# Forward pass of a transformer network with several kinds of attention

A Trainium2 kernel in Tile, and a series of changes to it. Each change is traced through the code, then its result is given.

The kernel runs a whole network on 1024 tokens in two halves of 512 columns, and most products are three matmuls over high and low `F32R` parts, made as `split` makes them. Python generators emit the instructions: `weave` and `mix` interleave a main generator with a fill or background one, so the order of `next` calls is the program order from which dependencies are taken. Weights stream through tags `wraw` (two slots), `wh` and `wl` (three slots each). PSUM is eight banks: one `mm`, one `op`, four `sc` and two `tp` tiles. During attention, `heads_attend` emits score rows, `head` advances `mla_next` or `prep64` for the following head, and `g_fill` supplies `g_ckv` and the output projections in between.

## The inputs

The reference program's inputs, by name, type and shape:

~~~text
x: float32 [1, 1024, 1024]
mem: float32 [1, 256, 1024]
norm_mix: float32 [1, 1024]
w_in: float32 [1, 1024, 1956]
q_norm: float32 [1, 256]
w_uq: float32 [1, 256, 384]
kv_norm: float32 [1, 128]
w_ukv: float32 [1, 128, 768]
f_bias: float32 [1, 4]
rel_bias: float32 [1, 4, 192]
out_norm: float32 [1, 1024]
w_o: float32 [1, 1024, 1024]
norm_cross: float32 [1, 1024]
norm_mem: float32 [1, 1024]
w_cq: float32 [1, 1024, 512]
w_ckv: float32 [1, 1024, 1024]
w_co: float32 [1, 512, 1024]
norm_ffn: float32 [1, 1024]
w_gu: float32 [1, 1024, 5632]
w_down: float32 [1, 2816, 1024]
final_norm: float32 [1024]
c_2: float32 [1, 1024]
norm_g_2: float32 [2, 1024]
ada_w_2: float32 [2, 1024, 3072]
ada_b_2: float32 [2, 3072]
a_w_in_2: float32 [1, 1024, 4096]
a_w_group_2: float32 [1, 4, 512, 512]
a_scale_2: float32 [1, 2048]
a_w_out_2: float32 [1, 2048, 1024]
kv_norm_g_2: float32 [1024]
kv_ada_w_2: float32 [1024, 2048]
kv_ada_b_2: float32 [2048]
w_kv_2: float32 [1024, 256]
b_w_in_2: float32 [1, 1024, 2048]
b_sinks_2: float32 [1, 16]
b_w_out_2: float32 [1, 1024, 1024]
rel_bias_2: float32 [32, 16]
final_g_2: float32 [1024]
~~~

## The kernel

This version passes the check below. Parts that the changes do not touch are left out, as marked.

~~~python
from contextlib import ExitStack
import concourse.bass as bass
import concourse.tile as tile
from concourse import mybir
from concourse._compat import with_exitstack
F32 = mybir.dt.float32
F32R = mybir.dt.float32r
BF16 = mybir.dt.bfloat16
AF = mybir.ActivationFunctionType
ALU = mybir.AluOpType
AX = mybir.AxisListType
PSUM = bass.MemoryType.PSUM
DRAM = bass.MemoryType.DRAM
S = 1024
HW = 512
EPS = 1e-6
NEG = -1e30
VCOLS = {}
_o = 0
for _n, _w in (
    ("norm_mix", 8), ("q_norm", 2), ("kv_norm", 1), ("out_norm", 8), ("norm_cross", 8),
    ("norm_mem", 8), ("norm_ffn", 8), ("final_norm", 8), ("c_2", 8), ("norm_g_2", 16),
# ... lines 23 to 27 left out
NVEC = _o
def run(*gens):
    for g in gens:
        for _ in g:
            pass
def chain(*gens):
    for g in gens:
        yield from g
def weave(main, fill=None, rate=0.0, bg=(), every=1):
    credit, n = 0.0, 0
    bg = list(bg)
    for t in main:
        yield t
        credit = min(credit + t * rate, 4.0)
        while fill is not None and credit > 0:
            try:
                u = next(fill)
            except StopIteration:
                fill = None
                break
            if u is None:
                break
            credit -= u
            yield u
        n += 1
        if n % every == 0:
            for g in list(bg):
                try:
                    next(g)
                except StopIteration:
                    bg.remove(g)
    for g in bg:
        run(g)
def mix(main, bg, every=1):
    for n, t in enumerate(main, 1):
        yield t
        if n % every == 0:
            next(bg, None)
@with_exitstack
def tile_net(ctx: ExitStack, tc: tile.TileContext, I: dict, out: bass.AP, dbg=None):
    nc = tc.nc
    V, A, G, T = nc.vector, nc.scalar, nc.gpsimd, nc.tensor
    def dump(name, ap):
        if dbg is not None and name in dbg:
            nc.sync.dma_start(out=dbg[name], in_=ap)
    cst = ctx.enter_context(tc.tile_pool(name="cst", bufs=1))
    tmpp = ctx.enter_context(tc.tile_pool(name="tmpp", bufs=5))
    smp = ctx.enter_context(tc.tile_pool(name="smp", bufs=24))
    wp = ctx.enter_context(tc.tile_pool(name="wp", bufs=3))
    dr = ctx.enter_context(tc.tile_pool(name="dr", bufs=1, space=DRAM))
    ps_mm = ctx.enter_context(tc.tile_pool(name="ps_mm", bufs=1, space=PSUM))
    ps_op = ctx.enter_context(tc.tile_pool(name="ps_op", bufs=1, space=PSUM))
    ps_sc = ctx.enter_context(tc.tile_pool(name="ps_sc", bufs=4, space=PSUM))
    ps_tp = ctx.enter_context(tc.tile_pool(name="ps_tp", bufs=2, space=PSUM))
    def tmp(name="tmp"):
        return tmpp.tile([128, 528], F32, tag="tmp", name=name)
    def mmtile(name="mm"):
        return ps_mm.tile([128, HW], F32, tag="mm", name=name)
    turn = [0]
    def wide(name="wd"):
        turn[0] += 1
        return sctile(name) if turn[0] % 5 else mmtile(name)
    def optile(name="op"):
        return ps_op.tile([128, HW], F32, tag="op", name=name)
    def sctile(name="sc"):
        return ps_sc.tile([128, HW], F32, tag="sc", name=name)
    def tptile(name="tp"):
        return ps_tp.tile([128, HW], F32, tag="tp", name=name)
    def small(w=8, name="sm"):
        return smp.tile([128, 8], F32, tag="sm", name=name)[:, :w]
    def hs(hf):
        return slice(hf * HW, (hf + 1) * HW)
    wlist, widx, wraw, wtile = [], {}, {}, {}
    wpos = [0, 0]
    def plan(key, src, n=1024):
        widx[key] = len(wlist)
        wlist.append((key, src, n))
    def load_w(upto):
        while wpos[0] < min(upto, len(wlist)):
            key, src, n = wlist[wpos[0]]
            raw = wp.tile([128, 1024], F32, tag="wraw", name="wraw", bufs=2)
# ... lines 109 to 112 left out
    def split_w(upto):
        while wpos[1] < min(upto, len(wlist)):
# ... lines 115 to 117 left out
            wh = wp.tile([128, 1024], F32R, tag="wh", name="wh")
            wl = wp.tile([128, 1024], F32R, tag="wl", name="wl")
# ... lines 120 to 127 left out
    def getw(key):
        split_w(widx[key] + 1)
        return wtile[key]
    def ahead(key):
        split_w(widx[key] + 3)
# ... lines 133 to 152 left out
    NCH = 11
    def plan_down(c, e=0):
        for jj in range(2):
            plan(("down", 2 * c + jj, e), I["w_down"][2 * c + jj])
# ... lines 157 to 181 left out
    NPART = 3
# ... lines 183 to 189 left out
    def split(h, l, src):
        A.activation(out=h, in_=src, func=AF.Copy)
        V.tensor_tensor(out=l, in0=src, in1=h.bitcast(F32), op=ALU.subtract)
    table = [None]
    def act_set(name):
        if table[0] != name:
            A.preload_act_table_set(name)
            table[0] = name
    LOGEXP, EXPTANH, SILU = "natural_log_exp_and_others", "exp_and_others", "silu_and_others"
    def gcopy(out, src):
        G.tensor_scalar(out=out, in0=src.bitcast(F32), scalar1=1.0, scalar2=1.0, op0=ALU.mult, op1=ALU.mult)
    def mm3(ps, wh, wl, xh, xl, start, stop):
        T.matmul(ps, lhsT=wh, rhs=xh, start=start, stop=False)
        T.matmul(ps, lhsT=wl, rhs=xh, start=False, stop=False)
        T.matmul(ps, lhsT=wh, rhs=xl, start=False, stop=stop)
    ident = cst.tile([128, 128], F32, name="ident")
    nc.sync.dma_start(out=ident, in_=I["k_ident"])
    vec = cst.tile([128, NVEC], F32, name="vec")
    nc.sync.dma_start(out=vec, in_=I["vec"])
    ones = cst.tile([128, 128], F32, name="ones")
    V.memset(ones, 1.0)
    identb = cst.tile([128, 128], BF16, name="identb")
    V.tensor_copy(out=identb, in_=ident)
    ada = cst.tile([128, 64], F32, name="ada")
    def vc(name, i=0, n=1):
        o, w = VCOLS[name]
        return vec[:, o + i:o + i + n]
    class Norm:
        def __init__(self, n, width=HW, eng=None, scale=None):
            self.n, self.width, self.eng, self.acc = n, width, eng or V, None
            self.scale = scale
        def add(self, a, i=0):
            kw = {} if self.scale is None else {"scale": self.scale(i)}
            if self.acc is None:
                self.acc = tmpp.tile([128, HW], F32, tag="acc", name="acc", bufs=3)[:, :self.width]
# ... lines 225 to 229 left out
        def total(self):
            n = self.width // 128
            ps = wide("ssq")[:, :n]
            for j in range(n):
                T.matmul(ps[:, j:j + 1], lhsT=self.acc[:, j * 128:(j + 1) * 128], rhs=ones[:, 0:1], start=True, stop=True)
            return ps
        def rstd(self):
            return spread(rsqrt(self.total(), self.n))
        def per_token(self, cols, rows):
            r = rsqrt(self.total(), self.n)
            V.tensor_copy(out=cols, in_=r)
            spread(r, rows)
# ... lines 242 to 253 left out
    def spread(r, o=None):
# ... lines 255 to 259 left out
        if o is None:
            o = tmpp.tile([128, HW], F32, tag="rs", name="rs", bufs=2)[:, :w]
# ... lines 262 to 272 left out
    def g_apply(aps, r, gains, X, shifts=None, k0=0):
        for i, a in enumerate(aps):
            apply_norm(a, r, gains(i), X[0][:, k0 + i, :], X[1][:, k0 + i, :], None if shifts is None else shifts(i))
            yield 0.0
    def order(nf, tail=2):
        o = []
        for f in range(max(nf - tail, 0)):
            o += [(f, 0), (f, 1)]
        t = list(range(max(nf - tail, 0), nf))
        return o + [(f, 0) for f in t] + [(f, 1) for f in t]
    def g_dense(wsel, seq, kt, X, evac, ps_of=None, k0=0, first=None):
        first = first or (lambda f: wsel(f)[0])
        for f, hf in seq:
            key, off = wsel(f)
            wh, wl = getw(key)
            ps = (ps_of or wide)()
            Xh, Xl = X[hf]
            for k in range(kt):
                sl = slice(off + k * 128, off + (k + 1) * 128)
                mm3(ps, wh[:, sl], wl[:, sl], Xh[:, k0 + k, :], Xl[:, k0 + k, :], k == 0, k == kt - 1)
                if k == kt - 1:
                    evac(f, hf, ps)
                if k == min(1, kt - 1):
                    ahead(first(f))
                yield 0.65
    d_ck = dr.tile([128, 4, 256], F32, name="d_ck")
    d_cv = dr.tile([128, 4, 256], F32, name="d_cv")
    d_qk = dr.tile([8, 128, S], F32, name="d_qk")
    d_v = dr.tile([8, 128, 512], F32, name="d_v")
    d_bc = dr.tile([4, 128, 384], F32, name="d_bc")
    d_bs = dr.tile([16, 128, 384], F32, name="d_bs")
    d_o = dr.tile([8, 128, S], F32, name="d_o")
    d_x = dr.tile([128, 8, S], F32, name="d_x")
    d_y1 = dr.tile([128, 8, S], F32, name="d_y1")
    lfst, fixst, yast, keepst, memst, xist = [ExitStack() for _ in range(6)]
    lfp = lfst.enter_context(tc.tile_pool(name="lfp", bufs=1, side="right"))
    lf = lfp.tile([96, S], F32, name="lf")
    afix = fixst.enter_context(tc.tile_pool(name="afix", bufs=1, side="right"))
    bct = afix.tile([128, 4, 256], F32, name="bct")
    on33 = afix.tile([33, 128], F32R, name="on33")
    maskb = afix.tile([128, 3, 128], BF16, name="maskb")
    yap = yast.enter_context(tc.tile_pool(name="yap", bufs=1, side="right"))
    ya = yap.tile([128, 4, S], F32, name="ya")
    keep = keepst.enter_context(tc.tile_pool(name="keep", bufs=1))
    cqh = keep.tile([128, 2, S], F32R, name="cqh")
    cql = keep.tile([128, 2, S], F32R, name="cql")
    ckh = keep.tile([128, S], F32R, name="ckh")
    ckl = keep.tile([128, S], F32R, name="ckl")
    kpe = keep.tile([96, S], F32, name="kpe")
    rope = keep.tile([128, S], F32, name="rope")
    mp = memst.enter_context(tc.tile_pool(name="mp", bufs=1))
    mh = mp.tile([128, 8, 256], F32R, name="mh")
    ml = mp.tile([128, 8, 256], F32R, name="ml")
    rm = mp.tile([128, 256], F32, name="rm")
    rmt = mp.tile([128, 2], F32, name="rmt")
    xp = xist.enter_context(tc.tile_pool(name="xin", bufs=1))
    X = [(xp.tile([128, 8, HW], F32R, name=f"xih{hf}"), xp.tile([128, 8, HW], F32R, name=f"xil{hf}"))
         for hf in range(2)]
    rx = xp.tile([128, S], F32, name="rx")
    rxt = xp.tile([128, 8], F32, name="rxt")
    cq = ya
    def g_raw(src, n, gain, h, l, nm, cols, rows):
        w = HW // n
        for q in range(8 // n):
            t = ring.tile([128, n, w], F32, tag="ring", name="ring", bufs=RING)
            nc.sync.dma_start(out=t, in_=src(q))
            for e in range(n):
                k = q * n + e
                A.activation(out=h[:, k, :], in_=t[:, e, :], func=AF.Copy, scale=vc(gain, k))
                V.scalar_tensor_tensor(out=l[:, k, :], in0=t[:, e, :], scalar=vc(gain, k), in1=h[:, k, :].bitcast(F32),
                                       op0=ALU.mult, op1=ALU.subtract)
                nm.add(t[:, e, :])
            yield 0.0
        nm.per_token(cols, rows)
        yield 0.0
    def g_x(hf):
        yield from g_raw(lambda q: I["xT"][:, q:q + 1, hs(hf)], 1, "norm_mix", *X[hf], Norm(1024, eng=G),
                         rxt[:, 4 * hf:4 * hf + 4], rx[:, hs(hf)])
        V.tensor_tensor(out=rope[0:64, hs(hf)], in0=rope[0:64, hs(hf)], in1=rx[0:64, hs(hf)], op=ALU.mult)
        yield 0.0
    def evac_in(f, hf, ps):
        if f == 0:
            V.tensor_tensor(out=kpe[64:96, hs(hf)], in0=ps[0:32], in1=rope[0:32, hs(hf)], op=ALU.mult)
# ... lines 356 to 367 left out
    def g_latent_norm():
        for hf in range(2):
# ... lines 370 to 374 left out
            yield 0.0
            yield from g_apply([cq[:, k, hs(hf)] for k in range(2)], r, lambda i: vc("q_norm", i),
                               (cqh[:, :, hs(hf)], cql[:, :, hs(hf)]))
            nm = Norm(128)
# ... lines 379 to 384 left out
    def g_setup(pool):
        mk = pool.tile([128, 3, 128], F32, name="mk")
        nc.sync.dma_start(out=mk, in_=I["k_masks"])
        oh = pool.tile([96, 2, 384], F32, name="oh")
        nc.sync.dma_start(out=oh, in_=I["k_ohc"])
        rb = pool.tile([96, 2, 4], F32, name="rb")
        nc.sync.dma_start(out=rb, in_=I["rel_bias"])
        z33 = pool.tile([33, 128], F32, name="z33")
# ... lines 393 to 410 left out
        bv = pool.tile([4, 384], F32, name="bv")
# ... lines 412 to 427 left out
    def g_in_v(b):
        w = [getw(("in_v", b, 0)), getw(("in_v", b, 1))]
        for st in range(8):
# ... lines 431 to 444 left out
            nc.sync.dma_start(out=d_v[st, :, b * 256:(b + 1) * 256], in_=t[:, :256])
    def inw(f):
        return ("in", f), 0
    RING = 4
    load_w(1)
    with tc.tile_pool(name="ring", bufs=1) as ring:
        in0 = lambda f: ("in", 0)
        gx = chain(g_x(0), g_x(1))
        nc.sync.dma_start(out=rope, in_=I["k_rope"])
        gd = [g_dense(inw, [(f, 0)], 8, X, evac_in, first=in0) for f in range(3)]
        for k in range(8):
            for _ in range(1 if k < 7 else 3):
                next(gx)
            for g in gd:
                next(g)
        run(*gd)
        gd = g_dense(inw, [(f, 1) for f in range(3)], 8, X, evac_in, first=in0)
        for k in range(7):
            next(gx)
            next(gd)
        run(gx, gd)
        gm = g_raw(lambda q: I["memT"][:, 2 * q:2 * q + 2], 2, "norm_mem", mh, ml, Norm(1024, 256, eng=G), rmt, rm)
        run(weave(g_dense(inw, [(3, 0), (3, 1)], 8, X, evac_in), bg=[gm], every=2))
    seq = [(f, hf) for f in range(4, 12) for hf in range(2)]
    with tc.tile_pool(name="aset", bufs=1) as aset:
        run(weave(g_dense(inw, seq[:4], 8, X, evac_in), bg=[g_setup(aset)]))
    run(weave(g_dense(inw, seq[4:], 8, X, evac_in), bg=[g_latent_norm()], every=4))
    run(g_in_v(0), g_in_v(1))
    xist.close()
# ... lines 474 to 494 left out
    def softmax_scale(n, sm, p, K):
        if n == 2:
            V.tensor_tensor(out=sm[:, 0:1], in0=sm[:, 0:1], in1=sm[:, 1:2], op=ALU.add)
        V.reciprocal(out=sm[:, 0:1], in_=sm[:, 0:1])
        G.tensor_scalar(out=p[:, :K], in0=p[:, :K], scalar1=sm[:, 0:1], scalar2=1.0, op0=ALU.mult, op1=ALU.mult)
    def g_attend(pool, rows, scores, maxes, exps, norm, items_after, live_max, head=None, ptb=2):
        groups, tpend, ppend, pmax, pexp = [], None, None, None, None
        r, u, live = 0, 0, 0
        while r < len(rows) or groups or tpend or ppend or pmax or pexp:
# ... lines 504 to 506 left out
            if tpend is not None:
                c, g, tp, w = tpend
                ph = pool.tile([128, 512], F32R, tag="pth", name="pth", bufs=ptb)
                pl = pool.tile([128, 512], F32R, tag="ptl", name="ptl", bufs=ptb)
                split(ph[:, :w], pl[:, :w], tp[:, :w])
                tpend, ppend = None, (c, g, ph, pl)
            if pmax is not None:
# ... lines 514 to 516 left out
                if it is not None:
                    n, items, get, done = it
                    c = {"get": get, "done": done, "left": sum(len(x[2]) for x in items), "first": True}
                    gs, cur, cnt = [], [], 0
                    for x in items:
# ... lines 522 to 551 left out
            if ppend is not None:
                c, g, ph, pl = ppend
                ppend = None
                if c["first"]:
                    c["ps"] = c["get"]()
                ps, t = c["ps"], 0.0
                for (blks, col, mms), o in g:
                    n = len(blks) * 128
                    for lhsT, which in mms:
                        m = lhsT.shape[-1]
                        c["left"] -= 1
                        T.matmul(ps[:m, col:col + n], lhsT=lhsT, rhs=(ph, pl)[which][:, o * 128:o * 128 + n],
                                 start=c["first"], stop=c["left"] == 0)
                        c["first"] = False
                        t += max(0.107, n / 2.4e3)
                if c["left"] == 0:
# ... lines 568 to 571 left out
    def heads_attend(pool, heads, scale_of, scores, items_of, out_of, prep, late, live_max=4):
        tiles, bg = {}, [None, None]
        def g_scores(row):
            segs, K, j0, t = scores(*row)
            return (segs, K, j0), t
        def maxes(row, handle):
            return handle + (softmax_max(handle[0], scale_of(row[0])),)
        def exps(row, st):
            segs, K, j0, nm = st
            p = pool.tile([128, S], F32, tag="p", name="p", bufs=live_max)
            tiles[row] = (p, j0)
            return len(segs), softmax_exp(segs, scale_of(row[0]), nm, p), p, K
        def items_after(row):
            h, b = row
            if b % 2 == 0:
                return None
            i = b // 2
            return (2, items_of(h, i, tiles.pop((h, b - 1)), tiles.pop((h, b))), optile, lambda ps: out_of(h, i, ps))
        def head(row, before):
            h, b = row
            if before:
                if b == 0 and bg[1] is not None:
                    run(bg[1])
                    bg[1] = None
                if row == (3, 0):
                    late()
                return
            if b == 1 and bg[0] != h:
                bg[0] = h
                n = heads.index(h) + 1
                bg[1] = prep(heads[n]) if n < len(heads) else None
            if bg[1] is not None:
                next(bg[1], None)
                next(bg[1], None)
        return g_attend(pool, [(h, b) for h in heads for b in range(8)], g_scores, maxes, exps,
                        lambda row, st: softmax_scale(*st), items_after, live_max, head)
    def fold(dst, ps, odd, w):
        a, b = (slice(64, 128), slice(0, 64)) if odd else (slice(0, 64), slice(64, 128))
        t = tmp("fold")
        A.activation(out=t[a, :w], in_=ps[b, :w], func=AF.Copy)
        V.tensor_tensor(out=dst, in0=ps[a, :w], in1=t[a, :w], op=ALU.add)
    ysst = ExitStack()
    yb, yc = ya[:, 0:2, :], ya[:, 2:4, :]
    with tc.tile_pool(name="at", bufs=1, side="right") as at:
        def qk(name):
            return at.tile([128, S], F32R, tag="qk", name=name, bufs=8)
        def vtile(name):
            return at.tile([128, 8, 128], F32R, tag="v", name=name, bufs=4)
# ... lines 620 to 624 left out
        def mla_v(h):
            vh, vl = mv[h] = vtile("vh"), vtile("vl")
            sl = slice(256 + h * 128, 256 + h * 128 + 128)
            for c in range(2):
                ps = mmtile()
                for j in range(4):
                    tk = slice((4 * c + j) * 128, (4 * c + j) * 128 + 128)
                    o = ps[:, j * 128:j * 128 + 128]
                    T.matmul(o, lhsT=ckh[:, tk], rhs=wvh[:, sl], start=True, stop=False)
                    T.matmul(o, lhsT=ckl[:, tk], rhs=wvh[:, sl], start=False, stop=False)
                    T.matmul(o, lhsT=ckh[:, tk], rhs=wvl[:, sl], start=False, stop=True)
                split(vh[:, 4 * c:4 * c + 4, :].rearrange("p a b -> p (a b)"),
                      vl[:, 4 * c:4 * c + 4, :].rearrange("p a b -> p (a b)"), ps)
                yield 0.0
        def mla_k(h):
# ... lines 640 to 642 left out
            yield 0.0
            sl = slice(h * 64, h * 64 + 64)
            for hf in range(2):
                ps = mmtile()
                mm3(ps[0:64], wkh[:, sl], wkl[:, sl], ckh[:, hs(hf)], ckl[:, hs(hf)], True, True)
                split(kh[0:64, hs(hf)], kl[0:64, hs(hf)], ps[0:64])
                yield 0.0
        def mla_q(h):
            qh, ql = mq[h] = qk("qh"), qk("ql")
            for hf in range(2):
                ps = mmtile()
                for k in range(2):
                    sl = slice((h * 2 + k) * 128, (h * 2 + k) * 128 + 128)
                    mm3(ps, wqh[:, sl], wql[:, sl], cqh[:, k, hs(hf)], cql[:, k, hs(hf)], k == 0, k == 1)
                qf = tmp("qf")
                A.activation(out=qf[0:64, :HW], in_=ps[0:64], func=AF.Copy)
                V.tensor_tensor(out=qf[64:96, :HW], in0=ps[64:96], in1=rope[64:96, hs(hf)], op=ALU.mult)
                t = tmp("rt")
                V.tensor_tensor(out=t[64:96, :HW], in0=ps[96:128], in1=rope[96:128, hs(hf)], op=ALU.mult)
                G.tensor_tensor(out=qf[64:96, :HW], in0=qf[64:96, :HW], in1=t[64:96, :HW], op=ALU.add)
                yield 0.0
                A.activation(out=qh[0:96, hs(hf)], in_=qf[0:96, :HW], func=AF.Copy)
                G.tensor_tensor(out=ql[0:96, hs(hf)], in0=qf[0:96, :HW], in1=qh[0:96, hs(hf)].bitcast(F32), op=ALU.subtract)
                yield 0.0
        def mla_scores(h, b):
            (qh, ql), (kh, kl) = mq[h], mk_[h]
            K = 128 * (b + 1)
            qs = slice(b * 128, b * 128 + 128)
            segs, t = [], 0.0
            for o in range(0, K, 512):
                w = min(512, K - o)
                ps = sctile()[:, :w]
                T.matmul(ps, lhsT=qh[0:96, qs], rhs=kh[0:96, o:o + w], start=True, stop=False)
                T.matmul(ps, lhsT=ql[0:96, qs], rhs=kh[0:96, o:o + w], start=False, stop=False)
# ... lines 677 to 696 left out
        def mla_out(h, i, ops):
            A.activation(out=ya[:, h, i * 256:(i + 1) * 256], in_=ops[:, :256], func=AF.Copy)
        def mla_next(h):
            yield from mla_k(h)
            yield from mla_q(h)
            yield from mla_v(h)
        def g_ckv():
            for f in range(8):
                wh, wl = getw(("ckv", f))
                ps = mmtile()[:, :256]
                for st in range(1 if f < 4 else 2):
                    for k in range(8):
                        sl = slice(k * 128, (k + 1) * 128)
                        if f < 4:
                            mm3(ps, wh[:, sl], wl[:, sl], mh[:, k, :], ml[:, k, :], k == 0, k == 7)
                        else:
                            tk = slice(st * 128, st * 128 + 128)
                            mm3(ps[:, tk], mh[:, k, tk], ml[:, k, tk], wh[:, sl], wl[:, sl], k == 0, k == 7)
                t = tmp("ckev")
                if f < 4:
                    V.tensor_tensor(out=t[:, :256], in0=ps, in1=rm, op=ALU.mult)
                    nc.sync.dma_start(out=d_ck[:, f, :], in_=t[:, :256])
                else:
                    for st in range(2):
                        tk = slice(st * 128, st * 128 + 128)
                        A.activation(out=t[:, tk], in_=ps[:, tk], func=AF.Copy, scale=rmt[:, st:st + 1])
                    nc.sync.dma_start(out=d_cv[:, f - 4, :], in_=t[:, :256])
                yield 2.6
        def ysplit():
            return [(ysp[0].tile([128, 4, HW], F32R, tag=f"Yh{hf}", name="Yh"),
                     ysp[0].tile([128, 4, HW], F32R, tag=f"Yl{hf}", name="Yl")) for hf in range(2)]
        def g_ynorm(src, nk, k0, Y):
            for hf in range(2):
# ... lines 730 to 734 left out
                yield 0.0
                yield from g_apply([src[:, k, hs(hf)] for k in range(nk)], r, lambda i: vc("out_norm", k0 + i), Y[hf])
        def g_wo(key, nf, kt, seq, src, dst, Y):
            t = {}
            def load(i):
                if i < len(seq):
                    f, hf = seq[i]
                    t[seq[i]] = tmpp.tile([128, HW], F32, tag="acc", name="xt", bufs=3)
                    nc.sync.dma_start(out=t[seq[i]], in_=src[:, f, hs(hf)])
            load(0)
            def evac(f, hf, ps):
                load(seq.index((f, hf)) + 1)
                x_ = t.pop((f, hf))
                V.tensor_tensor(out=x_, in0=x_, in1=ps, op=ALU.add)
                nc.sync.dma_start(out=dst[:, f, hs(hf)], in_=x_)
            yield from g_dense(lambda f: ((key, f // nf), (f % nf) * kt * 128), seq, kt, Y, evac, mmtile)
        fhf = [(f, hf) for f in range(8) for hf in range(2)]
        ops64 = {}
        def prep64(h):
            g = h - 4
            c0, r0 = g // 4 * 4 + g % 4 // 2, 64 * (g % 2)
            n = at.tile([128, S], F32, tag="qk", name="n", bufs=8)
# ... lines 757 to 791 left out
        def fox_scores(h, b):
            K = 128 * (b + 1)
# ... lines 794 to 796 left out
            for o in range(0, K, 512):
                w = min(512, K - o)
                ps = sctile()[:, :w]
                more = [(on33, c[:, o:o + w], slice(0, w))]
                if o + w == K:
# ... lines 802 to 821 left out
        def out64(h, i, ops):
            r0 = 64 * (h % 2)
            fold((yb if h < 8 else yc)[r0:r0 + 64, h % 4 // 2, i * 256:(i + 1) * 256], ops, h % 2, 256)
            done64[0] += 1
        def chk_scores(h, b):
            j0 = max(0, b - 4)
            K = 128 * (b + 1 - j0)
            qs = slice(b * 128, b * 128 + 128)
            wa = 128 * min(2, b + 1)
            psa = sctile()[:, :wa]
            t = scores64(psa, h, qs, slice((b + 1) * 128 - wa, (b + 1) * 128))
            segs = [(psa, K - wa, bct[:, h % 4, 256 - wa:256])]
            if K > wa:
                wb = K - wa
                psb = sctile()[:, :wb]
                more = [(identb, maskb[:, 2, :], slice(0, 128))] if b >= 4 else []
                t += scores64(psb, h, qs, slice(j0 * 128, j0 * 128 + wb), more)
                segs.append((psb, 0, None))
            return segs, K, j0, t
        SCORES = (mla_scores, fox_scores, chk_scores)
        ysp, c33, ndone, fills = [], [], [0], {}
        def items_of(h, i, t0, t1):
            return (mla_items if h < 4 else items64)(h, i, t0, t1)
        def out_of(h, i, ps):
            (mla_out if h < 4 else out64)(h, i, ps)
            ndone[0] += 1
        def prep(h):
            return mla_next(h) if h < 4 else prep64(h)
        def start64():
# ... lines 851 to 853 left out
            ysp.append(ysst.enter_context(tc.tile_pool(name="ysp", bufs=1)))
            z33 = tmp("z33")
            V.memset(z33[0:33, :512], 0.0)
            for i in range(2):
                c = ysp[0].tile([33, S], F32R, name=f"c33{i}")
# ... lines 859 to 861 left out
        def g_fill():
            fills["ckv"] = g_ckv()
            yield from fills["ckv"]
            while ndone[0] < 16:
                yield None
            Y = ysplit()
            for _ in g_ynorm(ya, 4, 0, Y):
                yield 0.2
            yield from g_wo("o_a", 2, 4, fhf, I["xT"], d_y1, Y)
            while ndone[0] < 32:
                yield None
            Y = ysplit()
            for _ in g_ynorm(yb, 2, 4, Y):
                yield 0.2
            yield from g_wo("o_b", 4, 2, fhf, d_y1, d_x, Y)
        fill = g_fill()
        run(mla_next(0))
        run(weave(heads_attend(at, range(12), lambda h: sc96 if h < 4 else 1.0,
                               lambda h, b: SCORES[h // 4](h, b), items_of, out_of, prep, start64, 5), fill, 0.7))
        Y = ysplit()
        gy = g_ynorm(yc, 2, 6, Y)
        run(weave(fill, bg=[gy], every=2))
        run(gy)
    yast.close()
    fixst.close()
    lfst.close()
    xst, xres = ExitStack(), ExitStack()
    Xp = xst.enter_context(tc.tile_pool(name="Xp", bufs=2, side="right"))
    xpool = xres.enter_context(tc.tile_pool(name="xpool", bufs=1, side="right"))
    x = xpool.tile([128, 8, S], F32, name="x")
# ... lines 892 to 894 left out
    def Xtile():
        return (Xp.tile([128, 8, HW], F32R, tag="Xh", name="Xh"), Xp.tile([128, 8, HW], F32R, tag="Xl", name="Xl"))
    def xt(k, hf):
        return x[:, k, hs(hf)]
    class Residual:
        def __init__(self, norm=True, gate=None, sums=1):
            self.nm = [Norm(1024), Norm(1024)] if norm else None
            self.gate = gate
# ... lines 903 to 910 left out
    def g_norm(nm, hf, gains, X, shifts=None):
        r = nm.rstd()
        yield 0.0
        yield from g_apply([xt(k, hf) for k in range(8)], r, gains, X, shifts)
    res = Residual()
    seqA, seqB = [(f, 0) for f in range(8)], [(f, 1) for f in range(8)]
    owc = lambda f: (("o_c", f // 4), (f % 4) * 256)
    X = [Xtile(), Xtile()]
    gn = lambda i: vc("norm_cross", i)
    oc0 = lambda f: ("o_c", 0)
    run(g_dense(owc, seqA, 2, Y, res, wide, first=oc0))
    run(weave(g_dense(owc, seqB, 2, Y, res, wide, first=oc0), bg=[g_norm(res.nm[0], 0, gn, X[0])]))
    ysst.close()
    dump("x1", x)
    with tc.tile_pool(name="cr", bufs=1) as cr:
        q = [(cr.tile([128, 4, HW], F32R, name=f"cqh{hf}"), cr.tile([128, 4, HW], F32R, name=f"cql{hf}"))
             for hf in range(2)]
        sc128 = 128.0 ** -0.5
        def evac_q(f, hf, ps):
            split(q[hf][0][:, f, :], q[hf][1][:, f, :], ps)
        cks, cvs = {}, {}
        def load_ck(h):
            t = tmp("ldk")[:, :256]
            nc.sync.dma_start(out=t, in_=d_ck[:, h, :])
            return t
        def load_cv(h):
            t = tmp("ldv")[:, :256].rearrange("p (a b) -> p a b", a=2)
            nc.sync.dma_start(out=t, in_=d_cv[:, h, :].rearrange("p (a b) -> p a b", a=2))
            return t
        def split_ck(h, t):
            cks[h] = [cr.tile([128, 256], F32R, tag=f"ck{e}", name="ck", bufs=2) for e in range(2)]
            split(*cks[h], t)
        def split_cv(h, t):
            cvs[h] = [cr.tile([128, 2, 128], F32R, tag=f"cv{e}", name="cv", bufs=2) for e in range(2)]
            split(*cvs[h], t)
        def g_cross_half(hf, Xo):
            qh, ql = q[hf]
            pts = {}
            def scores(row):
                h, b2 = row
                ck = cks[h]
                ps = sctile()
                for e in range(2):
                    qs = slice((2 * b2 + e) * 128, (2 * b2 + e) * 128 + 128)
# ... lines 955 to 959 left out
            def maxes(row, ps):
                mx = small(2, "mx")
                V.tensor_reduce(out=mx, in_=ps.rearrange("p (a b) -> p a b", a=2), op=ALU.max, axis=AX.X)
                V.tensor_scalar(out=mx, in0=mx, scalar1=-sc128, scalar2=None, op0=ALU.mult)
                return ps, mx
            def exps(row, st):
                h, b2 = row
                ps, mx = st
                if b2 == 0:
                    pts[h] = cr.tile([128, 4, 256], F32, tag="p", name="p", bufs=2)
# ... lines 970 to 975 left out
            def norm(row, st):
                pt, sm = st
                V.reciprocal(out=sm, in_=sm)
                for e in range(2):
                    G.tensor_scalar(out=pt[:, e, :], in0=pt[:, e, :], scalar1=sm[:, e:e + 1], scalar2=1.0,
                                    op0=ALU.mult, op1=ALU.mult)
# ... lines 982 to 1005 left out
        gB = g_norm(res.nm[1], 1, gn, X[1])
        run(weave(g_dense(cqw, [(0, 0), (1, 0), (0, 1), (1, 1)], 8, X, evac_q, first=lambda f: ("cq", 0)),
                  bg=[gB]))
        split_ck(0, load_ck(0))
        run(g_dense(cqw, [(2, 0), (2, 1), (3, 0)], 8, X, evac_q))
        Xo = [Xtile(), None]
        rest = g_dense(cqw, [(3, 1)], 8, X, evac_q, mmtile)
        ga = weave(g_cross_half(0, Xo[0]), rest, 1.0)
        run(ga)
        run(rest)
        Xo[1] = Xtile()
        cow = [lambda f, e=e: (("co", f // 2, e), (f % 2) * 512) for e in range(2)]
        res = Residual()
        coA = g_dense(cow[0], seqA, 4, Xo, res, mmtile)
        run(weave(g_cross_half(1, Xo[1]), coA, 0.75))
        run(coA)
        X = [Xtile(), None]
        gf = lambda i: vc("norm_ffn", i)
        run(weave(g_dense(cow[1], seqB, 4, Xo, res), bg=[g_norm(res.nm[0], 0, gf, X[0])], every=2))
        X[1] = Xtile()
    dump("x2", x)
    with tc.tile_pool(name="ff", bufs=2) as ff:
        cact = ff.tile([128, 8], F32, name="cact", bufs=1)
        act_set(SILU)
        A.activation(out=cact, in_=vc("c_2", 0, 8), func=AF.Silu)
        def g_modulation(ch):
            acc = ff.tile([128, 1024], F32, tag="aacc", name="aacc", bufs=1)
            raws = {}
            def load(k):
                if k < 8:
                    raws[k] = ff.tile([128, 1024], F32, tag="araw", name="araw")
                    nc.sync.dma_start(out=raws[k], in_=I["ada_w"][ch, k])
# ... lines 1038 to 1057 left out
        def g_gu(c, H):
            for jj in range(2):
                j = 2 * c + jj
                sg = {}
                def evac_g(f, hf, ps):
                    sg[hf] = tmp("sg")[:, :HW]
                    act_set(SILU)
                    A.activation(out=sg[hf], in_=ps, func=AF.Silu)
                def evac_u(f, hf, ps):
                    V.tensor_tensor(out=sg[hf], in0=sg[hf], in1=ps, op=ALU.mult)
                    split(H[0][:, jj, hf, :], H[1][:, jj, hf, :], sg[hf])
                yield from g_dense(lambda f: (("gate", j), 0), [(0, 0), (0, 1)], 8, X, evac_g, wide)
                yield from g_dense(lambda f: (("up", j), 0), [(0, 0), (0, 1)], 8, X, evac_u, wide)
        def g_down(c, H, seq, evac, e=0):
            w = [getw(("down", 2 * c + jj, e)) for jj in range(2)]
# ... lines 1073 to 1080 left out
        def Htile():
            return (ff.tile([128, 2, 2, HW], F32R, tag="Hh", name="Hh"), ff.tile([128, 2, 2, HW], F32R, tag="Hl", name="Hl"))
# ... lines 1083 to 1085 left out
        for c in range(NCH):
            Hs.append(Htile())
            if c == 0:
                run(mix(g_gu(c, Hs[c]), g_norm(res.nm[1], 1, gf, X[1]), 1))
            else:
                run(mix(g_gu(c, Hs[c]), mods, 5))
            if 1 <= c < NCH - 1:
                run(mix(g_down(c - 1, Hs[c - 1], seqA + seqB, add), mods, 3))
        run(mods)
        V.tensor_tensor(out=ada[:, 0:48], in0=ada[:, 0:48], in1=vc("ada_b_2", 0, 48), op=ALU.add)
# ... lines 1096 to 1100 left out
        gg = smp.tile([128, 8], F32, tag="gg", name="gg", bufs=1)
        V.tensor_tensor(out=gg, in0=vc("final_norm", 0, 8), in1=ada[:, 8:16], op=ALU.mult)
        def add_sums(f, hf, ps):
            add(f, hf, ps)
            for nm in sums[hf]:
                nm.add(xt(f, hf), f)
        def g_two_norms(hf, Xo, x5):
# ... lines 1108 to 1116 left out
            x5.append(r1)
            yield from g_apply([xt(k, hf) for k in range(8)], r2, lambda i: gg[:, i:i + 1], Xo,
                               lambda i: ada[:, i:i + 1])
        def g_x5(hf, x5):
# ... lines 1121 to 1127 left out
        X, x5 = [Xtile(), None], []
        run(weave(chain(g_down(9, Hs[9], seqB, add, 1), g_down(10, Hs[10], seqB, add_sums, 1)),
                  bg=[g_two_norms(0, X[0], x5)]))
        X[1] = Xtile()
    dump("x3", x)
    with tc.tile_pool(name="pl", bufs=1) as pl:
        cnt = pl.tile([128, 16], F32, name="cnt")
        nc.sync.dma_start(out=cnt, in_=I["k_cnt"])
        Ph = pl.tile([128, 4, S], F32R, name="Ph")
        Pl = pl.tile([128, 4, S], F32R, name="Pl")
        carry = pl.tile([128, 4, 16], F32, name="carry")
# ... lines 1139 to 1163 left out
        def evac_z(f, hf, ps):
            sz[f, hf] = pl.tile([128, HW], F32, tag="sz", name="sz", bufs=4)
            act_set(SILU)
            A.activation(out=sz[f, hf], in_=ps, func=AF.Silu)
# ... lines 1168 to 1192 left out
        for g in range(4):
            win = 2 << g
            useq = [(f, hf) for f in range(4) for hf in range(2)]
            if g == 0:
                useq = [(0, 0), (1, 0), (0, 1), (1, 1)] + useq[4:]
            gu = g_dense(lambda f: (("u", g * 4 + f), 0), useq, 8, X, lambda f, hf, ps: evac_u(win, f, hf, ps), wide,
                         first=(lambda f: ("u", 0 if f < 2 else f)) if g == 0 else None)
            if g == 0:
                run(mix(gu, chain(g_two_norms(1, X[1], x5), g_x5(0, x5), g_x5(1, x5)), 1))
                dump("x5", x)
            else:
                run(gu)
            for s in range(2):
                last = (g, s) == (3, 1)
                Y = [pl.tile([128, 2, 2, HW], F32R, tag=f"Y{e}", name="Y") for e in "hl"]
                for e, halves in enumerate(((0,), (1,)) if last else ((0, 1),)):
# ... lines 1209 to 1211 left out
                    gz = chain(
                        g_dense(lambda f: (("z", g * 4 + s * 2 + f, e), 0), zseq, 8, X, evac_z, wide),
                        g_group(g, s, e, halves, Y),
                        g_aout(g, s, e, [(f, hf) for hf in halves for f in range(8)], Y, rg if last else gate))
                    if last and e == 1:
                        XA = Xtile()
                        r = [None, None]
                        def g_kvnorm(hf, Xo):
                            r[hf] = rg.nm[hf].rstd()
                            yield 0.0
                            yield from g_apply([xt(k, hf) for k in range(8)], r[hf], lambda i: ada[:, 56 + i:57 + i], Xo,
                                               lambda i: ada[:, 48 + i:49 + i])
                        run(mix(gz, g_kvnorm(0, XA), 2))
                    else:
                        run(gz)
    dump("x6", x)
    pool_split[0] = True
    kv = ctx.enter_context(tc.tile_pool(name="kv", bufs=1))
    k1 = [kv.tile([128, S], F32R, name=f"k1{i}") for i in range(2)]
    k2 = kv.tile([128, S], F32R, name="k2")
    vv = kv.tile([128, 8, 2, 128], F32R, name="vv")
    snk = kv.tile([128, 16], F32, name="snk")
    nc.sync.dma_start(out=snk, in_=I["b_sinks_2"].to_broadcast([128, 16]))
    with tc.tile_pool(name="sset", bufs=1) as sset:
        ohs = sset.tile([32, 384], F32, name="ohs")
        nc.sync.dma_start(out=ohs, in_=I["k_ohs"])
        rbs = sset.tile([32, 16], F32, name="rbs")
        nc.sync.dma_start(out=rbs, in_=I["rel_bias_2"])
        mks = sset.tile([16, 384], F32, name="mks")
# ... lines 1241 to 1249 left out
        def evac_v(f, hf, ps):
            vt[hf] = tmp("vt")[:, :HW]
            A.activation(out=vt[hf], in_=ps, func=AF.Copy)
# ... lines 1253 to 1261 left out
        XB = Xtile()
        X = [XA, XB]
# ... lines 1264 to 1268 left out
        gB = g_kvnorm(1, XB)
        next(gB)
        kva = chain(g_dense(kw, [(0, 0)], 8, X, evac_k, first=kw0), g_dense(vw, [(0, 0)], 8, X, evac_v, first=kw0))
        run(mix(kva, gB, 1))
        run(gB)
        bv = sset.tile([16, 384], F32, name="bv")
        V.tensor_tensor(out=bv, in0=psb[:16, :384], in1=mks, op=ALU.add)
        nc.sync.dma_start(out=d_bs, in_=bv.rearrange("h (o t) -> h o t", o=1).to_broadcast([16, 128, 384]))
        XA = Xtile()
        gl = lambda hf, Xo: g_apply([xt(k, hf) for k in range(8)], r[hf], lambda i: ada[:, 32 + i:33 + i], Xo,
                                    lambda i: ada[:, 24 + i:25 + i])
        glA = gl(0, XA)
        kvb = chain(g_dense(kw, [(0, 1)], 8, X, evac_k, first=kw0), g_dense(vw, [(0, 1)], 8, X, evac_v, first=kw0))
        run(mix(kvb, glA, 1))
        run(glA)
        v_tokens(0)
        v_tokens(1)
        XB = Xtile()
        X = [XA, XB]
    with tc.tile_pool(name="sw", bufs=1) as sw:
        qs_, zs_ = {}, {}
        hl = lambda t: (slice(64, 128), slice(0, 64)) if t >= 4 else (slice(0, 64), slice(64, 128))
        def evac_sq(t, hf, ps):
            hi, lo = hl(t)
            q1 = [sw.tile([128, HW], F32R, tag="q1", name="q1", bufs=7) for _ in range(2)]
# ... lines 1294 to 1299 left out
        def evac_sz(t, hf, ps):
            zs_[t, hf] = tmpp.tile([128, HW], F32, tag="acc", name="zs", bufs=3)
            act_set(EXPTANH)
            A.activation(out=zs_[t, hf], in_=ps, func=AF.Tanh, scale=0.5)
            V.scalar_tensor_tensor(out=zs_[t, hf], in0=zs_[t, hf], scalar=1.0, in1=ps, op0=ALU.add, op1=ALU.mult)
        def two():
            turn[0] += 1
            return mmtile() if turn[0] % 2 else sctile()
        def g_qz(t):
            for hf in range(2):
                yield from g_dense(lambda f: (("q", t), 0), [(t, hf)], 8, X, evac_sq, two, first=lambda f: ("q", t))
                yield from g_dense(lambda f: (("bz", t), 0), [(t, hf)], 8, X, evac_sz, two, first=lambda f: ("q", t))
        bsts = {}
        def bst_load(t):
            if t < 8:
                bsts[t] = sw.tile([128, 2, 256], F32, tag="bst", name="bst", bufs=2)
                nc.sync.dma_start(out=bsts[t], in_=bass.AP(
                    tensor=d_bs.tensor, offset=d_bs.offset + 2 * t * 128 * 384 + 127,
                    ap=[[383, 128], [128 * 384, 2], [1, 256]]))
        def s_scores(row):
# ... lines 1320 to 1325 left out
            K = 128 * (b + 1 - k0)
            ps = sctile()
            for e in range(2):
                o = ps[:, e * 256:e * 256 + K]
# ... lines 1330 to 1345 left out
        def s_exp(row, st):
# ... lines 1347 to 1349 left out
            p = sw.tile([128, 2, 256], F32, tag="p", name="p", bufs=4)
# ... lines 1351 to 1373 left out
            def get():
                if b % 2 == 0:
                    opt["o"] = optile("ops")
                return opt["o"]
# ... lines 1378 to 1412 left out
        def g_final_fill():
            yield from g_load_o(range(6))
            yield from g_dense(lambda f: (("bo", f, 2), 0), [(f, hf) for f in range(NPART) for hf in range(2)], 6, Yx, gate, two)
            yield from g_load_o(range(6, 7))
# ... lines 1417 to 1443 left out
        def g_out(hf):
            yield from g_dense(lambda f: (("bo", f, hf), 0), [(f, hf) for f in range(NPART, 8)], 8, Yx, gate, wide)
            yield from g_dense(lambda f: (("bo", f, hf), 0), [(f, hf) for f in range(NPART)], 2, Yx, gate, wide, 6)
# ... lines 1447 to 1459 left out
def _layout(inp):
# ... lines 1461 to 1464 left out
    def ft(w, kt=None):
        K, F = w.shape
        return w.reshape(K // 128, 128, F // 128, 128).transpose(2, 1, 0, 3).reshape(F // 128, 128, K)
    def rows(w):
        return w.reshape(-1, 128, w.shape[1])
    def col(v):
        return v.reshape(-1, 128).T
# ... lines 1472 to 1489 left out
    def several(w, n):
        return w.reshape(-1, n, 128, w.shape[2]).transpose(0, 2, 1, 3).reshape(-1, 128, n * w.shape[2])
# ... lines 1492 to 1544 left out
def kernel(**inputs):
# ... lines 1546 to 1550 left out
    for name, a in _layout(inputs).items():
        arrays[f"in_{name}"] = a
        aps[name] = nc.dram_tensor(f"in_{name}", a.shape, F32, kind="ExternalInput").ap()
    out = nc.dram_tensor("out_0", (128, 8, S), F32, kind="ExternalOutput").ap()
# ... lines 1555 to 1559 left out
~~~

## The check

Each version is built for the chip and then run in the instruction-level simulator with its race detector on. The run must end, and the outputs must be finite and agree with the reference within bounds. A version can fail by a data race (a PSUM bank conflict among them), a semaphore race, a deadlock, NaN or inf, wrong values, a read of memory that it has not written, or a refusal by the build. The simulator fills memory that was never written with NaN and refuses most reads of bytes that still belong to an earlier tile. Tile gives a tile its slot at its first write; tiles of one tag take their slots in the order in which the code first writes them, while other ready work may be reordered; a deadlock over slots is found when the kernel is built.

## Change 1, to the kernel above

~~~diff
--- before.py
+++ after.py
@@ -633,6 +633,7 @@
                     T.matmul(o, lhsT=ckh[:, tk], rhs=wvh[:, sl], start=True, stop=False)
                     T.matmul(o, lhsT=ckl[:, tk], rhs=wvh[:, sl], start=False, stop=False)
                     T.matmul(o, lhsT=ckh[:, tk], rhs=wvl[:, sl], start=False, stop=True)
+                yield 1.3
                 split(vh[:, 4 * c:4 * c + 4, :].rearrange("p a b -> p (a b)"),
                       vl[:, 4 * c:4 * c + 4, :].rearrange("p a b -> p (a b)"), ps)
                 yield 0.0
@@ -645,6 +646,7 @@
             for hf in range(2):
                 ps = mmtile()
                 mm3(ps[0:64], wkh[:, sl], wkl[:, sl], ckh[:, hs(hf)], ckl[:, hs(hf)], True, True)
+                yield 0.65
                 split(kh[0:64, hs(hf)], kl[0:64, hs(hf)], ps[0:64])
                 yield 0.0
         def mla_q(h):
@@ -654,6 +656,7 @@
                 for k in range(2):
                     sl = slice((h * 2 + k) * 128, (h * 2 + k) * 128 + 128)
                     mm3(ps, wqh[:, sl], wql[:, sl], cqh[:, k, hs(hf)], cql[:, k, hs(hf)], k == 0, k == 1)
+                yield 1.3
                 qf = tmp("qf")
                 A.activation(out=qf[0:64, :HW], in_=ps[0:64], func=AF.Copy)
                 V.tensor_tensor(out=qf[64:96, :HW], in0=ps[64:96], in1=rope[64:96, hs(hf)], op=ALU.mult)
@@ -709,9 +712,11 @@
                         sl = slice(k * 128, (k + 1) * 128)
                         if f < 4:
                             mm3(ps, wh[:, sl], wl[:, sl], mh[:, k, :], ml[:, k, :], k == 0, k == 7)
+                            yield 0.33
                         else:
                             tk = slice(st * 128, st * 128 + 128)
                             mm3(ps[:, tk], mh[:, k, tk], ml[:, k, tk], wh[:, sl], wl[:, sl], k == 0, k == 7)
+                            yield 0.16
                 t = tmp("ckev")
                 if f < 4:
                     V.tensor_tensor(out=t[:, :256], in0=ps, in1=rm, op=ALU.mult)
@@ -721,7 +726,6 @@
                         tk = slice(st * 128, st * 128 + 128)
                         A.activation(out=t[:, tk], in_=ps[:, tk], func=AF.Copy, scale=rmt[:, st:st + 1])
                     nc.sync.dma_start(out=d_cv[:, f - 4, :], in_=t[:, :256])
-                yield 2.6
         def ysplit():
             return [(ysp[0].tile([128, 4, HW], F32R, tag=f"Yh{hf}", name="Yh"),
                      ysp[0].tile([128, 4, HW], F32R, tag=f"Yl{hf}", name="Yl")) for hf in range(2)]
~~~

The change adds yields between matmuls and evacuation in `mla_v`, `mla_k` and `mla_q`, and replaces `g_ckv`'s closing yield with one per `k` step. Two things are to be checked: whether the one `mm` slot can always be released when `g_ckv` and an `mla_*` generator each suspend holding `ps`, and whether `mla_next` still finishes each head's tiles before that head's `mla_scores` reads them.

With `yield 2.6` gone, every yield of `g_ckv` comes before the evacuation of its tile, so it holds the one `mm` slot at each suspension. It starts `f` = 0 before row (0, 1). There `head` calls `next` on `mla_next(1)` twice, and the `mm3` of `mla_k(1)` into `ps = mmtile()` waits for the slot. Six yields precede `qf = tmp("qf")` in `mla_q(1)`, so the seventh `next`, on row (0, 4), writes it from a later `mm` tile.

`g_ckv` evacuates after eight steps of 0.33: 2.64 of credit, 3.8 of attention time at rate 0.7, more than the five rows up to (0, 4), of at most 640 columns, and the first transposes give. So `tmp("ckev")` follows `qf` in tag `tmp`. The evacuation waits for `qf`, `qf` for `mla_q`'s `ps`, that for `mla_k`'s, and that for the evacuation, with 1 of 1 slots held.

At `b == 0`, `head` calls `run(bg[1])`, which exhausts `mla_next` however many yields it has. That order holds, but the build deadlocks.

Verdict: it deadlocks.

Result: the version deadlocked.

~~~text
DeadlockException: Deadlock detected!
Tile mm_1871 (needed by I-1872, InstMatmult from kernel.py::202) is waiting for a slot of tag 'mm' (without tag= or offset=, a tile's tag is its name) of pool 'ps_mm' (bufs=1); all of that tag's slots are held by mm_1846.
Tile wh_2124 (needed by I-2126, InstActivation from kernel.py::120) is waiting for a slot of tag 'wh' (without tag= or offset=, a tile's tag is its name) of pool 'wp' (bufs=3); all of that tag's slots are held by wh_1522, wh_1749, wh_1996.
Tile wraw_2128 (needed by I-2129, InstDMACopy from kernel.py::109) is waiting for a slot of tag 'wraw' (without tag= or offset=, a tile's tag is its name) of pool 'wp' (bufs=2); all of that tag's slots are held by wraw_1844, wraw_2000.
[cut]
~~~

## Change 2, to the kernel above

~~~diff
--- before.py
+++ after.py
@@ -626,7 +626,7 @@
             vh, vl = mv[h] = vtile("vh"), vtile("vl")
             sl = slice(256 + h * 128, 256 + h * 128 + 128)
             for c in range(2):
-                ps = mmtile()
+                ps = sctile()
                 for j in range(4):
                     tk = slice((4 * c + j) * 128, (4 * c + j) * 128 + 128)
                     o = ps[:, j * 128:j * 128 + 128]
@@ -643,14 +643,14 @@
             yield 0.0
             sl = slice(h * 64, h * 64 + 64)
             for hf in range(2):
-                ps = mmtile()
+                ps = sctile()
                 mm3(ps[0:64], wkh[:, sl], wkl[:, sl], ckh[:, hs(hf)], ckl[:, hs(hf)], True, True)
                 split(kh[0:64, hs(hf)], kl[0:64, hs(hf)], ps[0:64])
                 yield 0.0
         def mla_q(h):
             qh, ql = mq[h] = qk("qh"), qk("ql")
             for hf in range(2):
-                ps = mmtile()
+                ps = sctile()
                 for k in range(2):
                     sl = slice((h * 2 + k) * 128, (h * 2 + k) * 128 + 128)
                     mm3(ps, wqh[:, sl], wql[:, sl], cqh[:, k, hs(hf)], cql[:, k, hs(hf)], k == 0, k == 1)
~~~

The change makes `mla_v`, `mla_k` and `mla_q` take their PSUM tile from `sctile` instead of `mmtile`. Two things are to be checked: whether every wait for one of the four `sc` slots, now shared with `mla_scores`, ends without needing work queued behind it, and whether each projection's `ps` is fully read before its slot passes to a later score tile.

`ps_sc` has four slots, and a row with `K` above 512 takes two, so two such rows can make a projection's `ps` wait. Their readers, `softmax_max` and `softmax_exp`, take `segs`, a scale, `nm` and `p`, and nothing from `mla_next`, whose outputs serve the next head after `run(bg[1])`. First writes follow code order, so the holders stand ahead of the waiting `ps`, and a reader that the code writes after it may be reordered ahead of it. While `mla_next` runs, `mm` is left to `g_ckv`, which evacuates each tile before `yield 2.6`. A `ckev` behind `qf` in tag `tmp` thus waits only for `sc` tiles ahead of it, and every wait ends.

`mla_v` and `mla_k` call `split`, both readers of `ps`, before the next yield. `mla_q` reads `ps[0:64]`, `ps[64:96]` and `ps[96:128]` before the first yield of each half. The slot passes on only after these readers. In `mla_v` four groups start in one bank; the Trainium skill, "PSUM — Partial Sum Buffer", states that a start clears written bits, not data, and each group ends before the next begins.

Verdict: it passes the check.

Result: the version passed the check.

## Change 3, to the kernel above

~~~diff
--- before.py
+++ after.py
@@ -453,16 +453,14 @@
         nc.sync.dma_start(out=rope, in_=I["k_rope"])
         gd = [g_dense(inw, [(f, 0)], 8, X, evac_in, first=in0) for f in range(3)]
         for k in range(8):
-            for _ in range(1 if k < 7 else 3):
-                next(gx)
+            next(gx)
             for g in gd:
                 next(g)
+        next(gx)
+        next(gx)
         run(*gd)
-        gd = g_dense(inw, [(f, 1) for f in range(3)], 8, X, evac_in, first=in0)
-        for k in range(7):
-            next(gx)
-            next(gd)
-        run(gx, gd)
+        run(mix(g_dense(inw, [(f, 1) for f in range(3)], 8, X, evac_in, first=in0), gx))
+        run(gx)
         gm = g_raw(lambda q: I["memT"][:, 2 * q:2 * q + 2], 2, "norm_mem", mh, ml, Norm(1024, 256, eng=G), rmt, rm)
         run(weave(g_dense(inw, [(3, 0), (3, 1)], 8, X, evac_in), bg=[gm], every=2))
     seq = [(f, hf) for f in range(4, 12) for hf in range(2)]
~~~

The change moves the last two `next(gx)` calls of the first half after the dense loop, and drives the second half through `mix`. Two things are to be checked: whether `g_x(0)` has scaled `rope` by `rx` in program order before `evac_in` reads it, and whether `g_x(1)` writes each slice of `X[1]` before the `g_dense` step that reads it.

`g_x(0)` takes ten `next` calls. Eight write the slices of `X[0]`, the ninth runs `nm.per_token(cols, rows)`, whose `spread(r, rows)` writes `rx[:, hs(0)]`, and the tenth multiplies `rope[0:64, hs(0)]` by it. The new loop makes eight calls before the eighth `next(g)`. That step has `k == kt - 1`, so `g_dense` calls `evac_in` for `f` = 0, 1, 2.

`g_raw` scales by the gain alone, so the norm enters at evacuation. `f == 0` reads `rope` loaded but unscaled, and where `evac_in` multiplies by `rx[:, hs(0)]` it reads columns that nothing has written. The write stands later in program order, so it is made to wait for the read.

`mix` runs `yield t` before `next(bg, None)`, so step `k` of `f` = 0 reads slice `k` of `X[1]` one call before `g_x(1)` writes it. This second read of unwritten memory stands after the three evacuations of `hf` = 0, so `rx` stands first in program order.

Verdict: it reads memory that it has not written, or goes out of bounds.

Result: the version read memory that it had not written, or went out of bounds.

~~~text
RuntimeError: Attempt to read data for sbuf tensor rx_136 (id: 30) accessed memory that's uninitialized
~~~
